# A change to a kernel

A Trainium2 kernel in Tile for eight cores. Each change is traced through the code before it is run; then its result is given, and at the end why.

## The inputs

From the reference program:

~~~python
D_MODEL = 2048
BATCH = 1
SEQ = 256
DEPTH = 1
N_META = 16
GRID_W = 64
C_HY = 1024
HY_ORDER = 2
HY_EMB = 33
HY_HID = 64
SHORT_K = 3
C_FN = 1024
FN_GROUPS = 4
C_NA = 1024
NA_HEADS = 16
NA_HEAD_DIM = C_NA // NA_HEADS
NA_KH_MAX = 8
NA_KW = 16
NA_QB = 16
NA_KU = 32
N_BRANCH = 3
EPS = 1e-6
NEG_INF = -1e30
SPLIT_SIZES = ((HY_ORDER + 1) * C_HY, C_HY, C_FN, C_FN, 3 * C_NA, C_NA, N_BRANCH * D_MODEL)
N_IN = sum(SPLIT_SIZES)
kernel_name = 'hybrid_hyena_fnet_natten_encoder'
_drawn_inputs = setup_float32
def setup_float32(seed: int = 0) -> dict:
    key = jax.random.key(0)
    ks = jax.random.split(key, 24)
    def nrm(k, shape, std):
        return std * jax.random.normal(k, shape, jnp.float32)
    L = SEQ + N_META
    decay0 = jnp.linspace(math.log(1e-2) / 1.5, math.log(1e-2) / 0.3, C_HY, dtype=jnp.float32)
    return {
        'x': nrm(ks[0], (BATCH, SEQ, D_MODEL), 1.0),
        'meta_tokens': nrm(ks[1], (N_META, D_MODEL), 1.0),
        'norm_g': 1.0 + nrm(ks[2], (DEPTH, D_MODEL), 0.02),
        'w_in': nrm(ks[3], (DEPTH, D_MODEL, N_IN), D_MODEL ** -0.5),
        'hy_conv_w': nrm(ks[4], (DEPTH, SHORT_K, (HY_ORDER + 1) * C_HY), SHORT_K ** -0.5),
        'hy_conv_b': nrm(ks[5], (DEPTH, (HY_ORDER + 1) * C_HY), 0.02),
        'hy_flt_w1': nrm(ks[6], (DEPTH, HY_EMB, HY_HID), HY_EMB ** -0.5),
        'hy_flt_b1': nrm(ks[7], (DEPTH, HY_HID), 0.1),
        'hy_flt_w2': nrm(ks[8], (DEPTH, HY_HID, HY_HID), HY_HID ** -0.5),
        'hy_flt_b2': nrm(ks[9], (DEPTH, HY_HID), 0.1),
        'hy_flt_w3': nrm(ks[10], (DEPTH, HY_HID, HY_HID), HY_HID ** -0.5),
        'hy_flt_b3': nrm(ks[11], (DEPTH, HY_HID), 0.1),
        'hy_flt_w4': nrm(ks[12], (DEPTH, HY_HID, HY_ORDER * 2 * C_HY), 0.5 * L ** -0.5),
        'hy_flt_freq': 1.0 + nrm(ks[13], (DEPTH, HY_HID), 0.1),
        'hy_decay': jnp.broadcast_to(decay0, (DEPTH, HY_ORDER, 2, C_HY)) + nrm(ks[14], (DEPTH, HY_ORDER, 2, C_HY), 0.1),
        'hy_skip': nrm(ks[15], (DEPTH, HY_ORDER, C_HY), 0.5),
        'na_rpb': nrm(ks[16], (DEPTH, NA_HEADS, 2 * NA_KH_MAX - 1, 2 * NA_KW - 1), 0.1),
        'na_meta_bias': nrm(ks[17], (DEPTH, NA_HEADS, N_META), 0.1),
        'w_branch_a': nrm(ks[18], (DEPTH, C_HY, D_MODEL), C_HY ** -0.5),
        'w_branch_b': nrm(ks[19], (DEPTH, C_FN, D_MODEL), C_FN ** -0.5),
        'w_branch_c': nrm(ks[20], (DEPTH, C_NA, D_MODEL), C_NA ** -0.5),
        'w_out': nrm(ks[21], (DEPTH, D_MODEL, D_MODEL), D_MODEL ** -0.5),
        'final_g': 1.0 + nrm(ks[22], (D_MODEL,), 0.02),
    }
def setup_float32(seed=0):
    import zlib
    import numpy as np
    out = dict(_drawn_inputs(seed))
    spreads = {}
    factors = {'norm_g': 4.802,
     'hy_conv_b': 3.776,
     'na_rpb': 50.936,
     'na_meta_bias': 173.157,
     'final_g': 22.656}
    for name, (base, spread) in spreads.items():
        noise = np.random.default_rng([zlib.crc32(name.encode()), seed]).standard_normal(out[name].shape)
        drawn = base * np.exp(spread * noise) if base else spread * noise
        out[name] = jnp.asarray(drawn.astype(out[name].dtype))
    for name, factor in factors.items():
        out[name] = (out[name] * factor).astype(out[name].dtype)
    return out
def setup_inputs():
    return {k: jnp.asarray(v).astype(jnp.bfloat16) for k, v in setup_float32(0).items()}
~~~

## The kernel

This version passes the check below. Lines that stand in the diff are not repeated here, as marked.

~~~python
import math
import ml_dtypes
import numpy as np
from concourse import bass, mybir
BF = mybir.dt.bfloat16
F32 = mybir.dt.float32
ACT = mybir.ActivationFunctionType
ALU = mybir.AluOpType
AX = mybir.AxisListType
L = 272
NM = 16
P = 128
ALL = ("core_a", "core_b", "hbm")
def input_shard_spec():
    return {
        "hy_decay": (None, None, None, ALL),
        "hy_skip": (None, None, ALL),
        "na_rpb": (None, ALL, None, None),
        "na_meta_bias": (None, ALL, None),
        "w_branch_a": (None, None, ALL),
        "w_branch_b": (None, None, ALL),
        "w_branch_c": (None, None, ALL),
        "w_out": (None, None, ALL),
        "final_g": (ALL,),
    }
def _bf(a):
    return np.ascontiguousarray(a.astype(np.float32).astype(ml_dtypes.bfloat16))
def _constants():
    pos = np.arange(L, dtype=np.float64)
    om = np.pi * (2 * np.arange(L, dtype=np.float64) + 1) / (2 * L)
    ang = pos[:, None] * om[None, :]
    fwd = np.stack([np.cos(ang), -np.sin(ang)], axis=1)
    inv = np.stack([np.cos(ang).T / L, -np.sin(ang).T / L], axis=1)
    a2 = 2 * np.pi * pos[:, None] * pos[None, NM:] / L
    seqm = np.stack([np.cos(a2), -np.sin(a2)], axis=1)
    c = np.arange(256, dtype=np.float64)
    ac = 2 * np.pi * c[:, None] * c[None, :] / 256
    s = 0.5 / math.sqrt(L * 256)
    chm = np.stack([np.cos(ac), np.sin(ac)], axis=1) * s
    chm = np.stack([chm[:, :, 0:128], chm[:, :, 128:256]], axis=0).reshape(2, 256, 256)
    f32 = np.float32
    t = np.linspace(0.0, 1.0, L, dtype=f32)
    bands = 16
    w = (2.0 * math.pi * np.arange(L, dtype=f32) / L)[:, None]
    f = np.linspace(1e-4, bands - 1, bands, dtype=f32)[None, :]
    feats = np.concatenate([t[:, None], np.cos(f * w), -np.sin(f * w)], axis=-1).T
    negt = np.zeros((128, 3), f32)
    for k in range(3):
        n = min(128, L - k * 128)
        negt[:n, k] = -t[k * 128:k * 128 + n]
    qc = np.arange(64)
    cs = np.clip(qc - 8, 0, 48)
    kc = np.arange(64)
    ok = (kc[None, :] >= cs[:, None]) & (kc[None, :] < cs[:, None] + 16)
    mask = np.where(ok, 0.0, -1e30)
    mask = np.concatenate([mask[::-1], mask[::-1]], axis=0)
    flip = np.zeros((128, 128))
    for b in (0, 64):
        flip[b + np.arange(64), b + 63 - np.arange(64)] = 1.0
    def main(m):
        n = m.shape[2]
        return _bf(m[:256].reshape(2, 128, 2, n).transpose(1, 0, 2, 3).reshape(128, 4, n))
    three = {}
# ... lines 64 to 76 stand in the diff
        tc.sbuf_pool(name="sb", bufs=1) as sb,
        tc.sbuf_pool(name="wk", bufs=2) as wk,
        tc.psum_pool(name="pz", bufs=2) as pz,
        tc.psum_pool(name="pt", bufs=2) as pt,
        tc.psum_pool(name="pm", bufs=4) as pm,
# ... lines 82 to 318 stand in the diff
            short_conv(px2, 2, x2, 16)
            pc = pm.tile([128, 3, 128], F32, name="pc", tag="mx")
            for m in range(3):
                for i in range(6):
                    k, c = i // 2, i % 2
                    n = 16 if k == 2 else 128
                    nc.tensor.matmul(pc[:, m, :], inv[0:n, k, c, m * 128:(m + 1) * 128], R1[0:n, c, k, :], start=(i == 0), stop=(i == 5))
            z2 = T((128, 3, 128), "z2")
            nc.vector.tensor_tensor(z2[:], pc[:], x1T[:], ALU.mult)
            phg = zproj("hg", 0, 16)
            sg = gate2(phg, "sg_a")
            xg = T((128, 256), "xg")
            nc.vector.scalar_tensor_tensor(xg[:], sg[:], 0.5, x2[:, 16:L], ALU.mult, ALU.mult)
            R2 = spectrum(z2, 1)
            pq = zproj("q", 0, 16)
            qT = T((128, 256), "qT")
            nc.scalar.activation(qT[:], pq[:, 16:L], ACT.Copy, scale=0.125)
            pk_ = zproj("k")
            kT = T((128, L), "kT")
            nc.vector.tensor_copy(kT[:], pk_[:])
            pya = pm.tile([128, 256], F32, name="pya", tag="mx")
            for i in range(6):
                k, c = i // 2, i % 2
# ... lines 342 to 361 stand in the diff
            for h in range(2):
                ptp = pt.tile([128, 3, 256], BF, name="ptp", tag="tp")
# ... lines 364 to 371 stand in the diff
                    sme = wk.tile([128, 1], F32, name="sme")
                    nc.scalar.activation(pe[:], ps[:], ACT.Exp, bias=nmx[:], accum_out=sme[:])
                    rs = wk.tile([128, 1], F32, name="rs")
                    nc.vector.reciprocal(rs[:], sme[:])
# ... lines 376 to 382 stand in the diff
            for h in range(2):
                for k in range(3):
# ... lines 385 to 401 stand in the diff
                for c in range(2):
                    nc.tensor.matmul(pa[0:n, :], fT[:, c, k * 128:k * 128 + n], chm[:, c, :], start=(c == 0), stop=(c == 1))
                nc.vector.tensor_copy(A[0:n, k, :], pa[0:n, :])
            pfg = zproj("fg", 0, 16)
            sgb = gate2(pfg, "sg_b")
            pyb = pm.tile([128, 256], F32, name="pyb", tag="mx")
            for i in range(6):
                k, c = i // 2, i % 2
# ... lines 410 to 462 stand in the diff
~~~

## The check

Each version is built for the chip and then run in the instruction-level simulator with its race detector on. The run must end, and the outputs must be finite and agree with the reference within bounds. A version can fail by a data race, a semaphore race, a deadlock, NaN or inf, wrong values, a read of memory that it has not written, or a refusal by the build. The simulator fills memory that was never written with NaN and refuses most reads of bytes that still belong to an earlier tile. Tile gives a tile its slot at its first write; tiles of one tag take their slots in the order in which the code first writes them, while other ready work may be reordered; a deadlock over slots is found when the kernel is built.

## Change 1, to the kernel above

~~~diff
--- before.py
+++ after.py
@@ -64,13 +64,17 @@
     for n, m in (("fwd", fwd), ("inv", inv), ("seqm", seqm)):
         three[n] = main(m)
         three[n + "_t"] = _bf(m[256:])
-    return dict(three, chm=_bf(chm), feats=_bf(feats),
-                negt=negt, mask=_bf(mask), flip=_bf(flip), ident=_bf(np.eye(128)))
+    blk = (np.arange(128)[:, None] // 4 == np.arange(128)[None, :] // 4).astype(f32)
+    fpad = np.zeros((128, L), f32)
+    fpad[:33] = feats
+    early = np.concatenate([np.concatenate([blk, negt, np.zeros((128, 1), f32)], 1).view(ml_dtypes.bfloat16),
+                            _bf(np.eye(128)), _bf(fpad)], axis=1)
+    late = np.concatenate([_bf(mask), _bf(flip)], axis=1)
+    return dict(three, chm=_bf(chm), early=np.ascontiguousarray(early).view(f32), late=np.ascontiguousarray(late))
 def kernel(tc, ins, outs):
     nc = tc.nc
     C = {k: nc.inline_tensor(v, name="cst_" + k) for k, v in _constants().items()}
     pid = nc.sync.partition_id()
-    pida = nc.scalar.partition_id()
     out = outs[0]
     win = ins["w_in"].rearrange("o (k p) n -> p (o k) n", p=128)
     with (
@@ -82,237 +86,278 @@
     ):
         def T(shape, name, dt=BF, tag=None):
             return sb.tile(list(shape), dt, name=name, tag=tag or name)
-        xt = [T((128, 2048), "x0"), T((128, 2048), "x1"), T((16, 2048), "xm")]
-        nc.sync.dma_start(out=xt[0][:], in_=ins["x"][0, 0:128, :])
-        nc.sync.dma_start(out=xt[1][:], in_=ins["x"][0, 128:256, :])
-        nc.sync.dma_start(out=xt[2][:], in_=ins["meta_tokens"][:, :])
-        ident = T((128, 128), "ident")
-        nc.scalar.dma_start(out=ident[:], in_=C["ident"][:, :])
-        sm = T((32, 128), "sm")
+        xm = T((64, 512), "xm")
+        nc.sync.dma_start(out=xm[:], in_=ins["meta_tokens"].rearrange("t (q c) -> (t q) c", q=4))
+        xs = T((128, 512), "xs")
+        nc.sync.dma_start(
+            out=xs[:], in_=ins["x"].rearrange("o (r t) (q c) -> (o r) (t q) c", t=32, q=4)[bass.ds(pid, 1), :, :]
+            .rearrange("r p c -> (r p) c"))
+        early = T((128, 332), "early", F32)
+        nc.scalar.dma_start(out=early[:], in_=C["early"][:, :])
+        blk = early[:, 0:128]
+        negt = early[:, 128:131]
+        ident = early[:].bitcast(BF)[:, 264:392]
+        feats = early[:].bitcast(BF)[0:33, 392:664]
+        gB = T((128, 512), "gB")
+        nc.sync.dma_start(out=gB[:], in_=bass.AP(ins["norm_g"], 0, [[0, 32], [512, 4], [1, 512]]))
+        wz = {}
+        def loadw(key, col, n):
+            t = T((128, 16, n), "wz_" + key)
+            nc.sync.dma_start(out=t[:], in_=win[:, :, bass.ds(col, n)])
+            wz[key] = t
+        loadw("ma", pid * 256 + 10240, 256)
+        sm = T((32, 64), "sm")
         nc.vector.memset(sm[:], 0.0)
-        nc.scalar.dma_start(out=sm[0:16, :], in_=ins["norm_g"].rearrange("o (k p) -> (o k) p", p=128))
-        nc.scalar.dma_start(
-            out=sm[16:25, :],
-            in_=ins["hy_conv_w"].rearrange("o t (b c) -> (o t b) c", c=1024)[:, bass.ds(pida * 128, 128)])
-        nc.scalar.dma_start(
-            out=sm[25:28, :],
-            in_=ins["hy_conv_b"].rearrange("o (b c) -> (o b) c", c=1024)[:, bass.ds(pida * 128, 128)])
         for i, n in enumerate(("hy_flt_b1", "hy_flt_b2", "hy_flt_b3", "hy_flt_freq")):
-            nc.gpsimd.dma_start(out=sm[28 + i:29 + i, 0:64], in_=ins[n][:, :])
-        feats = T((33, L), "feats")
-        nc.scalar.dma_start(out=feats[:], in_=C["feats"][:, :])
+            nc.scalar.dma_start(out=sm[i:1 + i, :], in_=ins[n][:, :])
         w1 = T((33, 64), "w1")
         nc.scalar.dma_start(out=w1[:], in_=ins["hy_flt_w1"][0, :, :])
         w2 = T((64, 64), "w2")
         nc.scalar.dma_start(out=w2[:], in_=ins["hy_flt_w2"][0, :, :])
         w3 = T((64, 64), "w3")
         nc.scalar.dma_start(out=w3[:], in_=ins["hy_flt_w3"][0, :, :])
-        w4 = T((64, 4, 128), "w4")
-        nc.scalar.dma_start(
-            out=w4[:],
-            in_=ins["hy_flt_w4"].rearrange("o h (q c) -> (o h) q c", c=1024)[:, :, bass.ds(pida * 128, 128)])
-        dec = T((128, 512), "dec")
-        nc.gpsimd.dma_start(
-            out=dec[:], in_=ins["hy_decay"].rearrange("a o d c -> a (o d c)")[0, :].partition_broadcast(128))
-        skip = T((1, 256), "skip")
-        nc.gpsimd.dma_start(out=skip[:], in_=ins["hy_skip"].rearrange("a o c -> a (o c)"))
-        negt = T((128, 3), "negt", F32)
-        nc.gpsimd.dma_start(out=negt[:], in_=C["negt"][:, :])
-        fwd = T((128, 3, 2, 384), "fwd")
-        inv = T((128, 3, 2, 384), "inv")
-        nc.gpsimd.memset(fwd[:, :, :, 272:384], 0.0)
-        nc.gpsimd.memset(inv[:, :, :, 272:384], 0.0)
-        seqm = T((128, 3, 2, 256), "seqm")
-        chm = T((128, 2, 256), "chm")
-        def load3(dst, name, n, eng):
-            eng.dma_start(out=dst[:, 0:2, :, 0:n].rearrange("p k c j -> p (k c) j"), in_=C[name][:, :, :])
-            eng.dma_start(out=dst[0:16, 2, :, 0:n], in_=C[name + "_t"][:, :, :])
-        mask = T((128, 64), "mask")
-        flip = T((128, 128), "flip")
-        rp = T((128, 2, 6, 64), "rp")
-        mbt = T((128, 2, 16), "mbt")
-        wz = {}
-        def loadw(key, col, n):
-            t = T((128, 16, n), "wz_" + key)
-            nc.sync.dma_start(out=t[:], in_=win[:, :, bass.ds(col, n)])
-            wz[key] = t
-        load3(fwd, "fwd", 272, nc.sync)
+        xn = [T((128, 17, 8, 16), "xn%d" % i) for i in range(2)]
+        xsn = [T((128, 2, 8, 16), "xsn%d" % i) for i in range(2)]
         ys = {b: T((128, 256), "ys_" + b) for b in "abc"}
         yg = {b: T((128, 8, 256), "yg_" + b) for b in "abc"}
-        ms = [T((128, 256), "ms%d" % i) for i in range(2)]
-        mg = [T((128, 8, 256), "mg%d" % i) for i in range(2)]
+        ms = [T((128, 256), "ms0"), T((128, 128), "ms1"), T((128, 128), "ms2")]
+        mg = [T((128, 8, 256), "mg0"), T((128, 8, 128), "mg1"), T((128, 8, 128), "mg2")]
         hs = [T((128, 130), "hs%d" % i, F32) for i in range(2)]
         hg = [T((128, 8, 130), "hg%d" % i, F32) for i in range(2)]
-        psm = pt.tile([128, 32], BF, name="psm", tag="tp")
-        nc.tensor.transpose(psm[:], sm[:], ident[0:32, 0:32])
-        smT = T((128, 32), "smT", F32)
-        nc.vector.tensor_copy(smT[:], psm[:])
-        fq = T((64, 1), "fq", F32)
-        nc.vector.tensor_scalar(fq[:], smT[0:64, 31:32], 1.0 / (2.0 * math.pi), None, ALU.mult)
-        mhalf = T((128, 3), "mhalf", F32)
+        mhalf = T((128, 2), "mhalf", F32)
         nc.vector.memset(mhalf[:], -0.5)
-        ssq = T((128, 3), "ssq", F32)
+        ssq = T((128, 2), "ssq", F32)
         nc.vector.memset(ssq[:], 1.0)
-        junk = T((128, 2048), "junk", tag="wz_ng")
-        junk2 = T((128, 2048), "junk2", tag="wz_fg")
-        nc.scalar.activation(junk[:], xt[0][:], ACT.Square, accum_out=ssq[:, 0:1])
-        nc.vector.scalar_tensor_tensor(junk2[:], xt[1][:], 1.0, xt[1][:], ALU.mult, ALU.mult, accum_out=ssq[:, 1:2])
-        nc.scalar.activation(junk[0:16, :], xt[2][:], ACT.Square, accum_out=ssq[0:16, 2:3])
-        ms_ = T((128, 3), "msq", F32)
-        nc.vector.tensor_scalar(ms_[:], ssq[:], 1.0 / 2048.0, 1e-6, ALU.mult, ALU.add)
-        rstd = T((128, 3), "rstd", F32)
-        nc.gpsimd.tensor_tensor(rstd[:], ms_[:], mhalf[:], ALU.pow)
-        for i in range(3):
-            n = 16 if i == 2 else 128
-            nc.vector.tensor_scalar(xt[i][:], xt[i][:], rstd[0:n, i:i + 1], None, ALU.mult)
-        xnT = T((128, 16, L), "xnT")
-        for g in range(8):
-            p = pt.tile([128, 2, L], BF, name="ptx", tag="tp")
+        junk = T((128, 512), "junk")
+        xg = T((128, 512), "xg")
+        xmg = T((64, 512), "xmg")
+        nc.vector.scalar_tensor_tensor(junk[0:64, :], xm[:], 1.0, xm[:], ALU.mult, ALU.mult, accum_out=ssq[0:64, 1:2])
+        nc.vector.scalar_tensor_tensor(junk[:], xs[:], 1.0, xs[:], ALU.mult, ALU.mult, accum_out=ssq[:, 0:1])
+        pss = pt.tile([128, 2], F32, name="pss", tag="tp")
+        nc.tensor.matmul(pss[:], blk, ssq[:], start=True, stop=True)
+        nc.vector.tensor_tensor(xmg[:], xm[:], gB[0:64, :], ALU.mult)
+        msq = T((128, 2), "msq", F32)
+        nc.vector.tensor_scalar(msq[:], pss[:], 1.0 / 2048.0, 1e-6, ALU.mult, ALU.add)
+        rstd = T((128, 2), "rstd", F32)
+        nc.gpsimd.tensor_tensor(rstd[:], msq[:], mhalf[:], ALU.pow)
+        nc.vector.tensor_tensor(xg[:], xs[:], gB[:], ALU.mult)
+        nc.vector.tensor_scalar(xg[:], xg[:], rstd[:, 0:1], None, ALU.mult)
+        nc.vector.tensor_scalar(xmg[:], xmg[:], rstd[0:64, 1:2], None, ALU.mult)
+        for h in range(2):
+            p = pt.tile([128, 2, 128], BF, name="ptx", tag="tp")
             for j in range(2):
-                k = 2 * g + j
-                nc.tensor.transpose(p[:, j, 16:144], xt[0][:, k * 128:(k + 1) * 128], ident[:])
-                nc.tensor.transpose(p[:, j, 144:272], xt[1][:, k * 128:(k + 1) * 128], ident[:])
-                nc.tensor.transpose(p[:, j, 0:16], xt[2][:, k * 128:(k + 1) * 128], ident[0:16, 0:16])
-            if g % 2 == 0:
-                nc.vector.tensor_tensor(
-                    xnT[:, 2 * g:2 * g + 2, :], p[:],
-                    smT[:, 2 * g:2 * g + 2].unsqueeze(2).broadcast_to([128, 2, L]), ALU.mult)
-            else:
-                for j in range(2):
-                    nc.scalar.activation(xnT[:, 2 * g + j, :], p[:, j, :], ACT.Copy, scale=smT[:, 2 * g + j:2 * g + j + 1])
-        MAGIC = 12582912.0
-        hprev = feats
-        for i, w in enumerate((w1, w2, w3)):
-            ph = pm.tile([64, L], F32, name="ph", tag="mx")
-            nc.tensor.matmul(ph[:], w[:], hprev[:], start=True, stop=True)
-            u_ = wk.tile([64, L], F32, name="mlp_u")
-            nc.vector.tensor_scalar(u_[:], ph[:], smT[0:64, 28 + i:29 + i], fq[:], ALU.add, ALU.mult)
-            r_ = wk.tile([64, L], F32, name="mlp_r")
-            nc.vector.tensor_scalar(r_[:], u_[:], MAGIC, MAGIC, ALU.add, ALU.subtract)
-            nc.vector.tensor_tensor(u_[:], u_[:], r_[:], ALU.subtract)
-            h_ = wk.tile([64, L], BF, name="mlp_h")
-            nc.scalar.activation(h_[:], u_[:], ACT.Sin, scale=6.2831845)
-            hprev = h_
-        ad = T((128, 512), "ad", F32)
-        nc.vector.scalar_tensor_tensor(ad[:], dec[:], -1.0, dec[:], ALU.mult, ALU.max)
-        kk = T((128, 3, 4, 128), "kk")
-        ksum = T((128, 3, 2, 128), "ksum")
-        kdif = T((128, 3, 2, 128), "kdif")
-        for k in range(3):
-            n = 16 if k == 2 else 128
-            pk = pm.tile([128, 512], F32, name="pk", tag="mx")
-            nc.tensor.matmul(pk[0:n, :], hprev[:, k * 128:k * 128 + n], w4[:].rearrange("h q c -> h (q c)"), start=True, stop=True)
-            ex = wk.tile([128, 512], F32, name="ex")
-            nc.scalar.activation(ex[0:n, :], ad[0:n, :], ACT.Exp, scale=negt[0:n, k:k + 1])
-            nc.vector.tensor_tensor(kk[0:n, k, :, :].rearrange("p q c -> p (q c)"), pk[0:n, :], ex[0:n, :], ALU.mult)
-            if k == 0:
-                nc.vector.tensor_copy(
-                    kk[0:1, 0, :, :].rearrange("p (o d) c -> p o d c", d=2)[:, :, 1, :],
-                    skip[:].rearrange("p (o c) -> p o c", o=2))
-            kv = kk[0:n, k, :, :].rearrange("p (o d) c -> p o d c", d=2)
-            nc.gpsimd.tensor_tensor(ksum[0:n, k, :, :], kv[:, :, 0, :], kv[:, :, 1, :], ALU.add)
-            nc.gpsimd.tensor_tensor(kdif[0:n, k, :, :], kv[:, :, 1, :], kv[:, :, 0, :], ALU.subtract)
-        Kf = T((128, 2, 2, 3, 128), "Kf")
-        for m in range(3):
-            pK = pm.tile([128, 2, 256], F32, name="pK", tag="mx")
-            for c in range(2):
-                src = ksum if c == 0 else kdif
-                for k in range(3):
-                    n = 16 if k == 2 else 128
-                    nc.tensor.matmul(
-                        pK[:, c, :], fwd[0:n, k, c, m * 128:(m + 1) * 128],
-                        src[0:n, k, :, :].rearrange("p o c -> p (o c)"), start=(k == 0), stop=(k == 2))
-            nc.scalar.activation(Kf[:, 0, :, m, :], pK[:, 0, :].rearrange("p (o c) -> p o c", o=2), ACT.Copy)
-            nc.vector.tensor_copy(Kf[:, 1, :, m, :], pK[:, 1, :].rearrange("p (o c) -> p o c", o=2))
-        loadw("u", pid * 128, 128)
-        loadw("x1", pid * 128 + 1024, 128)
-        load3(inv, "inv", 272, nc.sync)
-        loadw("x2", pid * 128 + 2048, 128)
-        loadw("hg", pid * 128 + 3072, 128)
-        loadw("q", pid * 128 + 6144, 128)
-        loadw("k", pid * 128 + 7168, 128)
-        loadw("v", pid * 128 + 8192, 128)
-        nc.sync.dma_start(out=mask[:], in_=C["mask"][:, :])
-        nc.sync.dma_start(out=flip[:], in_=C["flip"][:, :])
+                nc.tensor.transpose(p[:, j, :], xg[:, (2 * h + j) * 128:(2 * h + j + 1) * 128], ident)
+            for j in range(2):
+                dst = xsn[h][:, :, 4 * j:4 * j + 4, :]
+                src = p[:, j, :].rearrange("p (s t q) -> p s q t", s=2, q=4)
+                if j == 0:
+                    nc.vector.tensor_copy(dst, src)
+                else:
+                    nc.scalar.activation(dst, src, ACT.Copy)
+        pmt = pt.tile([128, 4, 64], BF, name="pmt", tag="tp")
+        for j in range(4):
+            nc.tensor.transpose(pmt[:, j, :], xmg[:, j * 128:(j + 1) * 128], ident[0:64, 0:64])
         for h in range(2):
-            for lo in range(2):
-                nc.sync.dma_start(
-                    out=rp[64 * lo:64 * lo + 64, h, :, :],
-                    in_=bass.AP(ins["na_rpb"], h * 465 + (5 - lo) * 31 - 48, [[1, 64], [31, 6], [1, 64]]))
-        nc.sync.dma_start(
-            out=mbt[:].rearrange("p h m -> p (h m)"),
-            in_=ins["na_meta_bias"].rearrange("a h m -> a (h m)")[0, :].partition_broadcast(128))
-        loadw("ng", pid * 128 + 9216, 128)
-        loadw("fn", (pid // 2) * 256 + 4096, 256)
-        load3(seqm, "seqm", 256, nc.sync)
-        nc.sync.dma_start(out=chm[:], in_=C["chm"].rearrange("h (k p) n -> h p k n", p=128)[bass.ds(pid % 2, 1), :, :, :].rearrange("h p k n -> (h p) k n"))
-        loadw("fg", pid * 128 + 5120, 128)
-        loadw("mc", pid * 256 + 10240 + 4096, 256)
-        loadw("mb", pid * 256 + 10240 + 2048, 256)
-        loadw("ma", pid * 256 + 10240, 256)
-        def zproj(key, c0=0, lo=0):
-            p = pz.tile([128, L], F32, name="pzt", tag="z")
-            w = wz[key]
-            for k in range(16):
-                nc.tensor.matmul(p[:, lo:L], w[:, k, c0:c0 + 128], xnT[:, k, lo:L], start=(k == 0), stop=(k == 15))
-            return p
-        def short_conv(p, b, o, lo):
-            cw = lambda t: smT[:, 16 + 3 * t + b:17 + 3 * t + b]
-            acc = wk.tile([128, L], F32, name="cacc")
-            nc.scalar.activation(acc[:, lo:L], p[:, lo:L], ACT.Identity, bias=smT[:, 25 + b:26 + b], scale=cw(1))
-            a = max(lo, 1)
-            nc.vector.scalar_tensor_tensor(acc[:, a:L], p[:, a - 1:L - 1], cw(0), acc[:, a:L], ALU.mult, ALU.add)
-            nc.vector.scalar_tensor_tensor(o[:, lo:L - 1], p[:, lo + 1:L], cw(2), acc[:, lo:L - 1], ALU.mult, ALU.add)
-            nc.vector.tensor_copy(o[:, L - 1:L], acc[:, L - 1:L])
-        def gate2(p, name):
-            th = wk.tile([128, 256], F32, name="gth")
-            nc.scalar.activation(th[:], p[:, 16:L], ACT.Tanh, scale=0.5)
-            g = T((128, 256), name)
-            nc.vector.scalar_tensor_tensor(g[:], th[:], 1.0, p[:, 16:L], ALU.add, ALU.mult)
-            return g
-        upad = T((128, 384), "upad")
-        x1pad = T((128, 384), "x1pad")
-        nc.gpsimd.memset(upad[:, 272:384], 0.0)
-        nc.gpsimd.memset(x1pad[:, 272:384], 0.0)
-        def to_tok(src, name):
-            p = pt.tile([128, 3, 128], BF, name="ptt", tag="tp")
+            nc.vector.tensor_copy(
+                xn[h][:, 0, :, :].rearrange("p (j q) t -> p j q t", q=4),
+                pmt[:, 2 * h:2 * h + 2, :].rearrange("p j (t q) -> p j q t", q=4))
+        load_order = mybir.EngineType.SP, mybir.EngineType.Pool
+        groups = [list(range(8))]
+        recvs = [xn[0][:, 1:17], xn[1][:, 1:17]] + [t[:] for t in (yg["a"], yg["b"], yg["c"], *mg, *hg)]
+        with (
+            tc.manual_schedule(engines=set(load_order)),
+            tc.collective(replica_groups=groups, shared_outs=recvs, sems=10) as cc,
+        ):
+            def gather(dst, src, i):
+                inc = cc.remote_dma_broadcast_einops(dst, src, remote_sem=cc.sems[i], repeat="R p f -> S p R f")
+                cc.wait_inc(cc.sems[i], inc, acquire=[dst])
+            for h in range(2):
+                gather(xn[h][:, 1:17].rearrange("p (r s) k t -> p r (s k t)", r=8),
+                       xsn[h][:].rearrange("p s k t -> p (s k t)"), 8 + h)
+            wz["u"] = T((128, 16, 128), "wz_u")
+            nc.gpsimd.memset(wz["u"][0:1, 0, 0:1], 0.0)
+            dec = T((128, 512), "dec")
+            nc.gpsimd.dma_start(
+                out=dec[:], in_=ins["hy_decay"].rearrange("a o d c -> a (o d c)")[0, :].partition_broadcast(128))
+            skip = T((1, 256), "skip")
+            nc.gpsimd.dma_start(out=skip[:], in_=ins["hy_skip"].rearrange("a o c -> a (o c)"))
+            fwd = T((128, 3, 2, 384), "fwd")
+            inv = T((128, 3, 2, 384), "inv")
+            nc.gpsimd.memset(fwd[:, :, :, 272:384], 0.0)
+            nc.gpsimd.memset(inv[:, :, :, 272:384], 0.0)
+            upad = T((128, 384), "upad")
+            x1pad = T((128, 384), "x1pad")
+            nc.gpsimd.memset(upad[:, 272:384], 0.0)
+            nc.gpsimd.memset(x1pad[:, 272:384], 0.0)
+            def load3(dst, name, n):
+                nc.sync.dma_start(out=dst[:, 0:2, :, 0:n].rearrange("p k c j -> p (k c) j"), in_=C[name][:, :, :])
+                nc.sync.dma_start(out=dst[0:16, 2, :, 0:n], in_=C[name + "_t"][:, :, :])
+            nc.sync.dma_start(out=wz["u"][:], in_=win[:, :, bass.ds(pid * 128, 128)])
+            w4 = T((64, 4, 128), "w4")
+            nc.sync.dma_start(
+                out=w4[:],
+                in_=ins["hy_flt_w4"].rearrange("o h (q c) -> (o h) q c", c=1024)[:, :, bass.ds(pid * 128, 128)])
+            cv = T((12, 128), "cv")
+            nc.sync.dma_start(
+                out=cv[0:9, :],
+                in_=ins["hy_conv_w"].rearrange("o t (b c) -> (o t b) c", c=1024)[:, bass.ds(pid * 128, 128)])
+            nc.sync.dma_start(
+                out=cv[9:12, :],
+                in_=ins["hy_conv_b"].rearrange("o (b c) -> (o b) c", c=1024)[:, bass.ds(pid * 128, 128)])
+            loadw("mc", pid * 256 + 10240 + 4096, 256)
+            loadw("x1", pid * 128 + 1024, 128)
+            load3(fwd, "fwd", 272)
+            loadw("x2", pid * 128 + 2048, 128)
+            load3(inv, "inv", 272)
+            loadw("hg", pid * 128 + 3072, 128)
+            loadw("q", pid * 128 + 6144, 128)
+            loadw("k", pid * 128 + 7168, 128)
+            late = T((128, 192), "late")
+            nc.sync.dma_start(out=late[:], in_=C["late"][:, :])
+            mask = late[:, 0:64]
+            flip = late[:, 64:192]
+            rp = T((128, 2, 6, 64), "rp")
+            for h in range(2):
+                for lo in range(2):
+                    nc.sync.dma_start(
+                        out=rp[64 * lo:64 * lo + 64, h, :, :],
+                        in_=bass.AP(ins["na_rpb"], h * 465 + (5 - lo) * 31 - 48, [[1, 64], [31, 6], [1, 64]]))
+            mbt = T((128, 2, 16), "mbt")
+            nc.sync.dma_start(
+                out=mbt[:].rearrange("p h m -> p (h m)"),
+                in_=ins["na_meta_bias"].rearrange("a h m -> a (h m)")[0, :].partition_broadcast(128))
+            loadw("v", pid * 128 + 8192, 128)
+            loadw("ng", pid * 128 + 9216, 128)
+            loadw("fn", (pid // 2) * 256 + 4096, 256)
+            seqm = T((128, 3, 2, 256), "seqm")
+            load3(seqm, "seqm", 256)
+            chm = T((128, 2, 256), "chm")
+            nc.sync.dma_start(out=chm[:], in_=C["chm"].rearrange("h (k p) n -> h p k n", p=128)[bass.ds(pid % 2, 1), :, :, :].rearrange("h p k n -> (h p) k n"))
+            loadw("fg", pid * 128 + 5120, 128)
+            loadw("mb", pid * 256 + 10240 + 2048, 256)
+            wb = {b: T((128, 8, 256), "wb_" + b) for b in "acb"}
+            for b in "acb":
+                nc.sync.dma_start(out=wb[b][:], in_=ins["w_branch_" + b].rearrange("o (k p) n -> p (o k) n", p=128))
+            psm = pt.tile([64, 32], BF, name="psm", tag="tp")
+            nc.tensor.transpose(psm[:], sm[:], ident[0:32, 0:32])
+            fb = T((64, 32), "fb", F32)
+            nc.vector.tensor_copy(fb[:], psm[:])
+            fq = T((64, 1), "fq", F32)
+            nc.vector.tensor_scalar(fq[:], fb[:, 3:4], 1.0 / (2.0 * math.pi), None, ALU.mult)
+            MAGIC = 12582912.0
+            hprev = feats
+            for i, w in enumerate((w1, w2, w3)):
+                ph = pm.tile([64, L], F32, name="ph", tag="mx")
+                nc.tensor.matmul(ph[:], w[:], hprev, start=True, stop=True)
+                u_ = T((64, L), "mlp_u%d" % i, F32, tag="mlp_u")
+                nc.vector.tensor_scalar(u_[:], ph[:], fb[:, i:1 + i], fq[:], ALU.add, ALU.mult)
+                r_ = T((64, L), "mlp_r%d" % i, F32, tag="mlp_r")
+                nc.vector.tensor_scalar(r_[:], u_[:], MAGIC, MAGIC, ALU.add, ALU.subtract)
+                nc.vector.tensor_tensor(u_[:], u_[:], r_[:], ALU.subtract)
+                h_ = wk.tile([64, L], BF, name="mlp_h")
+                nc.scalar.activation(h_[:], u_[:], ACT.Sin, scale=6.2831845)
+                hprev = h_[:]
+            ad = T((128, 512), "ad", F32)
+            nc.vector.scalar_tensor_tensor(ad[:], dec[:], -1.0, dec[:], ALU.mult, ALU.max)
+            kk = T((128, 3, 4, 128), "kk")
+            ksum = T((128, 3, 2, 128), "ksum")
+            kdif = T((128, 3, 2, 128), "kdif")
             for k in range(3):
-                nc.tensor.transpose(p[:, k, :], src[:, k * 128:(k + 1) * 128], ident[:])
-            t = T((128, 3, 128), name)
-            nc.scalar.activation(t[:], p[:], ACT.Copy)
-            return t
-        def spectrum(v, o):
-            V = wk.tile([128, 2, 384], BF, name="Vs")
-            for c in range(2):
-                pv = pm.tile([128, 3, 128], F32, name="pv", tag="mx")
-                for m in range(3):
+                n = 16 if k == 2 else 128
+                pk = pm.tile([128, 512], F32, name="pk", tag="mx")
+                nc.tensor.matmul(pk[0:n, :], hprev[:, k * 128:k * 128 + n], w4[:].rearrange("h q c -> h (q c)"), start=True, stop=True)
+                ex = wk.tile([128, 512], F32, name="ex")
+                nc.scalar.activation(ex[0:n, :], ad[0:n, :], ACT.Exp, scale=negt[0:n, k:k + 1])
+                nc.vector.tensor_tensor(kk[0:n, k, :, :].rearrange("p q c -> p (q c)"), pk[0:n, :], ex[0:n, :], ALU.mult)
+                if k == 0:
+                    nc.vector.tensor_copy(
+                        kk[0:1, 0, :, :].rearrange("p (o d) c -> p o d c", d=2)[:, :, 1, :],
+                        skip[:].rearrange("p (o c) -> p o c", o=2))
+                kv = kk[0:n, k, :, :].rearrange("p (o d) c -> p o d c", d=2)
+                nc.gpsimd.tensor_tensor(ksum[0:n, k, :, :], kv[:, :, 0, :], kv[:, :, 1, :], ALU.add)
+                nc.gpsimd.tensor_tensor(kdif[0:n, k, :, :], kv[:, :, 1, :], kv[:, :, 0, :], ALU.subtract)
+            Kf = T((128, 2, 2, 3, 128), "Kf")
+            for m in range(3):
+                pK = pm.tile([128, 2, 256], F32, name="pK", tag="mx")
+                for c in range(2):
+                    src = ksum if c == 0 else kdif
                     for k in range(3):
                         n = 16 if k == 2 else 128
-                        nc.tensor.matmul(pv[:, m, :], fwd[0:n, k, c, m * 128:(m + 1) * 128], v[0:n, k, :], start=(k == 0), stop=(k == 2))
-                nc.scalar.activation(V[:, c, :], pv[:].rearrange("p a b -> p (a b)"), ACT.Copy)
-            t1 = wk.tile([128, 2, 384], BF, name="sp1")
-            t2 = wk.tile([128, 2, 384], BF, name="sp2")
-            kr = Kf[:, 0, o, :, :].rearrange("p a b -> p (a b)").unsqueeze(1).broadcast_to([128, 2, 384])
-            ki = Kf[:, 1, o, :, :].rearrange("p a b -> p (a b)").unsqueeze(1).broadcast_to([128, 2, 384])
-            nc.vector.tensor_tensor(t1[:], V[:], kr, ALU.mult)
-            nc.vector.tensor_tensor(t2[:], V[:], ki, ALU.mult)
-            R = wk.tile([128, 2, 3, 128], BF, name="spR")
-            Rf = R[:].rearrange("p c a b -> p c (a b)")
-            nc.vector.tensor_tensor(Rf[:, 0, :], t1[:, 0, :], t2[:, 1, :], ALU.add)
-            nc.vector.tensor_tensor(Rf[:, 1, :], t1[:, 1, :], t2[:, 0, :], ALU.subtract)
-            return R
-        groups = [list(range(8))]
-        recvs = [yg["a"], yg["b"], yg["c"], mg[0], mg[1], hg[0], hg[1]]
-        with tc.collective(replica_groups=groups, shared_outs=[t[:] for t in recvs], sems=7) as cc:
-            def gather(dst, src, i):
-                inc = cc.remote_dma_broadcast_einops(dst[:], src[:], remote_sem=cc.sems[i], repeat="R p f -> S p R f")
-                cc.wait_inc(cc.sems[i], inc, acquire=[dst[:]])
+                        nc.tensor.matmul(
+                            pK[:, c, :], fwd[0:n, k, c, m * 128:(m + 1) * 128],
+                            src[0:n, k, :, :].rearrange("p o c -> p (o c)"), start=(k == 0), stop=(k == 2))
+                nc.scalar.activation(Kf[:, 0, :, m, :], pK[:, 0, :].rearrange("p (o c) -> p o c", o=2), ACT.Copy)
+                nc.vector.tensor_copy(Kf[:, 1, :, m, :], pK[:, 1, :].rearrange("p (o c) -> p o c", o=2))
+            def zproj(key, c0=0, lo=0):
+                p = pz.tile([128, L], F32, name="pzt", tag="z")
+                w = wz[key]
+                for i in range(16):
+                    h, j, q = i // 8, (i // 4) % 2, i % 4
+                    nc.tensor.matmul(
+                        p[:, lo:L].rearrange("p (s t) -> p s t", t=16), w[:, 4 * q + 2 * h + j, c0:c0 + 128],
+                        xn[h][:, lo // 16:17, 4 * j + q, :], start=(i == 0), stop=(i == 15))
+                return p
+            def short_conv(p, b, o, lo):
+                cw = lambda t: cvT[:, 3 * t + b:1 + 3 * t + b]
+                acc = wk.tile([128, L], F32, name="cacc")
+                nc.scalar.activation(acc[:, lo:L], p[:, lo:L], ACT.Identity, bias=cvT[:, 9 + b:10 + b], scale=cw(1))
+                a = max(lo, 1)
+                nc.vector.scalar_tensor_tensor(acc[:, a:L], p[:, a - 1:L - 1], cw(0), acc[:, a:L], ALU.mult, ALU.add)
+                nc.vector.scalar_tensor_tensor(o[:, lo:L - 1], p[:, lo + 1:L], cw(2), acc[:, lo:L - 1], ALU.mult, ALU.add)
+                nc.vector.tensor_copy(o[:, L - 1:L], acc[:, L - 1:L])
+            def gate2(p, name):
+                th = wk.tile([128, 256], F32, name="gth")
+                nc.scalar.activation(th[:], p[:, 16:L], ACT.Tanh, scale=0.5)
+                g = T((128, 256), name)
+                nc.vector.scalar_tensor_tensor(g[:], th[:], 1.0, p[:, 16:L], ALU.add, ALU.mult)
+                return g
+            def to_tok(src, name):
+                p = pt.tile([128, 3, 128], BF, name="ptt", tag="tp")
+                for k in range(3):
+                    nc.tensor.transpose(p[:, k, :], src[:, k * 128:(k + 1) * 128], ident)
+                t = T((128, 3, 128), name)
+                nc.scalar.activation(t[:], p[:], ACT.Copy)
+                return t
+            def spectrum(v, o):
+                V = wk.tile([128, 2, 384], BF, name="Vs")
+                for c in range(2):
+                    pv = pm.tile([128, 3, 128], F32, name="pv", tag="mx")
+                    for m in range(3):
+                        for k in range(3):
+                            n = 16 if k == 2 else 128
+                            nc.tensor.matmul(pv[:, m, :], fwd[0:n, k, c, m * 128:(m + 1) * 128], v[0:n, k, :], start=(k == 0), stop=(k == 2))
+                    nc.scalar.activation(V[:, c, :], pv[:].rearrange("p a b -> p (a b)"), ACT.Copy)
+                t1 = wk.tile([128, 2, 384], BF, name="sp1")
+                t2 = wk.tile([128, 2, 384], BF, name="sp2")
+                kr = Kf[:, 0, o, :, :].rearrange("p a b -> p (a b)").unsqueeze(1).broadcast_to([128, 2, 384])
+                ki = Kf[:, 1, o, :, :].rearrange("p a b -> p (a b)").unsqueeze(1).broadcast_to([128, 2, 384])
+                nc.vector.tensor_tensor(t1[:], V[:], kr, ALU.mult)
+                nc.vector.tensor_tensor(t2[:], V[:], ki, ALU.mult)
+                R = wk.tile([128, 2, 3, 128], BF, name="spR")
+                Rf = R[:].rearrange("p c a b -> p c (a b)")
+                nc.vector.tensor_tensor(Rf[:, 0, :], t1[:, 0, :], t2[:, 1, :], ALU.add)
+                nc.vector.tensor_tensor(Rf[:, 1, :], t1[:, 1, :], t2[:, 0, :], ALU.subtract)
+                return R
+            tg = {}
+            def merge_gate(b, m):
+                p = zproj("m" + b, m * 128, 16)
+                t = T((128, 256), "tg_%s%d" % (b, m))
+                nc.scalar.activation(t[:], p[:, 16:L], ACT.Tanh, scale=0.5)
+                tg[b, m] = t
+            merge_gate("a", 0)
+            merge_gate("a", 1)
+            pcv = pt.tile([128, 12], BF, name="pcv", tag="tp")
+            nc.tensor.transpose(pcv[:], cv[:], ident[0:12, 0:12])
+            cvT = T((128, 12), "cvT", F32)
+            nc.vector.tensor_copy(cvT[:], pcv[:])
             pu = zproj("u")
             short_conv(pu, 0, upad, 0)
             uT = to_tok(upad, "uT")
+            merge_gate("c", 0)
             px1 = zproj("x1")
             short_conv(px1, 1, x1pad, 0)
             x1T = to_tok(x1pad, "x1T")
+            merge_gate("c", 1)
             R1 = spectrum(uT, 0)
             px2 = zproj("x2")
             x2 = T((128, L), "x2c")
@@ -342,20 +387,20 @@
                 n = 16 if k == 2 else 128
                 nc.tensor.matmul(pya[:], R2[0:n, c, k, :], inv[0:n, k, c, 16:272], start=(i == 0), stop=(i == 5))
             nc.vector.tensor_tensor(ys["a"][:], pya[:], xg[:], ALU.mult)
-            gather(yg["a"], ys["a"], 0)
+            gather(yg["a"][:], ys["a"][:], 0)
             pv_ = zproj("v")
             vT = T((128, L), "vT")
             nc.scalar.activation(vT[:], pv_[:], ACT.Copy)
             ptv = pt.tile([128, 3, 128], BF, name="ptv", tag="tp")
             for k in range(3):
                 n = 16 if k == 2 else 128
-                nc.tensor.transpose(ptv[0:n, k, :], vT[:, k * 128:k * 128 + n], ident[:])
+                nc.tensor.transpose(ptv[0:n, k, :], vT[:, k * 128:k * 128 + n], ident)
             V = T((128, 3, 128), "Vtok")
             nc.vector.tensor_copy(V[:, 0:2, :], ptv[:, 0:2, :])
             nc.vector.tensor_copy(V[0:16, 2, :], ptv[0:16, 2, :])
             nc.gpsimd.tensor_tensor(
                 rp[:].rearrange("p h j c -> p (h j) c"), rp[:].rearrange("p h j c -> p (h j) c"),
-                mask[:].unsqueeze(1).broadcast_to([128, 12, 64]), ALU.add)
+                mask.unsqueeze(1).broadcast_to([128, 12, 64]), ALU.add)
             png = zproj("ng", 0, 16)
             sgc = gate2(png, "sg_c")
             PT = T((128, 2, 3, 256), "PT")
@@ -364,8 +409,8 @@
                 for t in range(2):
                     ps = pm.tile([128, L], F32, name="ps", tag="mx")
                     nc.tensor.matmul(ps[:], qT[64 * h:64 * h + 64, t * 128:(t + 1) * 128], kT[64 * h:64 * h + 64, :], start=True, stop=False)
-                    nc.tensor.matmul(ps[:, 16:L], flip[:], rp[:, h, 2 - 2 * t:6 - 2 * t, :].rearrange("p j c -> p (j c)"), start=False, stop=False)
-                    nc.tensor.matmul(ps[:, 0:16], ident[:], mbt[:, h, :], start=False, stop=True)
+                    nc.tensor.matmul(ps[:, 16:L], flip, rp[:, h, 2 - 2 * t:6 - 2 * t, :].rearrange("p j c -> p (j c)"), start=False, stop=False)
+                    nc.tensor.matmul(ps[:, 0:16], ident, mbt[:, h, :], start=False, stop=True)
                     nmx = wk.tile([128, 1], F32, name="nmx")
                     nc.vector.tensor_reduce(nmx[:], ps[:], axis=AX.X, op=ALU.max, negate=True)
                     pe = wk.tile([128, L], BF, name="pe")
@@ -376,7 +421,7 @@
                     nc.vector.tensor_scalar(pe[:], pe[:], rs[:], None, ALU.mult)
                     for k in range(3):
                         n = 16 if k == 2 else 128
-                        nc.tensor.transpose(ptp[0:n, k, t * 128:(t + 1) * 128], pe[:, k * 128:k * 128 + n], ident[:])
+                        nc.tensor.transpose(ptp[0:n, k, t * 128:(t + 1) * 128], pe[:, k * 128:k * 128 + n], ident)
                 nc.scalar.activation(PT[:, h, 0:2, :], ptp[:, 0:2, :], ACT.Copy)
                 nc.vector.tensor_copy(PT[0:16, h, 2, :], ptp[0:16, 2, :])
             po = pm.tile([128, 256], F32, name="po", tag="mx")
@@ -385,17 +430,18 @@
                     n = 16 if k == 2 else 128
                     nc.tensor.matmul(po[64 * h:64 * h + 64, :], V[0:n, k, 64 * h:64 * h + 64], PT[0:n, h, k, :], start=(k == 0), stop=(k == 2))
             nc.vector.scalar_tensor_tensor(ys["c"][:], po[:], 0.5, sgc[:], ALU.mult, ALU.mult)
-            gather(yg["c"], ys["c"], 1)
-            wb = {}
-            for b in "cba":
-                wb[b] = T((128, 8, 256), "wb_" + b, tag={"c": "wz_u", "b": "wz_x1", "a": "wz_x2"}[b])
-            for b in "cba":
-                nc.sync.dma_start(out=wb[b][:], in_=ins["w_branch_" + b].rearrange("o (k p) n -> p (o k) n", p=128))
-            fT = T((128, 2, L), "fT")
+            gather(yg["c"][:], ys["c"][:], 1)
+            wo = T((128, 16, 256), "wo", tag="wz_ma")
+            nc.sync.dma_start(out=wo[:], in_=ins["w_out"].rearrange("o (k p) n -> p (o k) n", p=128))
+            xres = T((128, 2, 256), "xres", tag="xg")
+            nc.sync.dma_start(out=xres[:], in_=ins["x"].rearrange("o (t p) n -> p (o t) n", p=128)[:, :, bass.ds(pid * 256, 256)])
+            fg = T((128, 256), "fgain", tag="junk")
+            nc.sync.dma_start(out=fg[:], in_=ins["final_g"][:].partition_broadcast(128))
+            fT = T((128, 2, L), "fT", tag="xs")
             for c in range(2):
                 pf = zproj("fn", c * 128)
                 nc.scalar.activation(fT[:, c, :], pf[:], ACT.Copy)
-            A = T((128, 3, 256), "A")
+            A = T((128, 3, 256), "A", tag="gB")
             for k in range(3):
                 n = 16 if k == 2 else 128
                 pa = pm.tile([128, 256], F32, name="pa", tag="mx")
@@ -410,53 +456,53 @@
                 n = 16 if k == 2 else 128
                 nc.tensor.matmul(pyb[:], A[0:n, k, c * 128:(c + 1) * 128], seqm[0:n, k, c, :], start=(i == 0), stop=(i == 5))
             nc.vector.tensor_tensor(ys["b"][:], pyb[:], sgb[:], ALU.mult)
-            gather(yg["b"], ys["b"], 2)
-            wo = T((128, 16, 256), "wo", tag="wz_fn")
-            nc.sync.dma_start(out=wo[:], in_=ins["w_out"].rearrange("o (k p) n -> p (o k) n", p=128))
-            xres = T((128, 2, 256), "xres")
-            nc.sync.dma_start(out=xres[:], in_=ins["x"].rearrange("o (t p) n -> p (o t) n", p=128)[:, :, bass.ds(pid * 256, 256)])
-            fg = T((128, 256), "fgain")
-            nc.sync.dma_start(out=fg[:], in_=ins["final_g"][:].partition_broadcast(128))
-            tg = {}
-            for b in "acb":
-                for m in range(2):
-                    p = zproj("m" + b, m * 128, 16)
-                    t = T((128, 256), "tg_%s%d" % (b, m))
-                    nc.scalar.activation(t[:], p[:, 16:L], ACT.Tanh, scale=0.5)
-                    tg[b, m] = t
-            for m in range(2):
+            gather(yg["b"][:], ys["b"][:], 2)
+            merge_gate("b", 0)
+            merge_gate("b", 1)
+            def branches(m, t0, n, dst):
                 acc = None
                 for b in "acb":
-                    p = pm.tile([128, 256], F32, name="pb", tag="mx")
+                    p = pm.tile([128, n], F32, name="pb", tag="mx")
                     for r in range(8):
-                        nc.tensor.matmul(p[:], wb[b][:, r, m * 128:(m + 1) * 128], yg[b][:, r, :], start=(r == 0), stop=(r == 7))
-                    t = wk.tile([128, 256], F32, name="mt_" + b)
-                    nc.vector.scalar_tensor_tensor(t[:], tg[b, m][:], 1.0, p[:], ALU.add, ALU.mult)
+                        nc.tensor.matmul(p[:], wb[b][:, r, m * 128:(m + 1) * 128], yg[b][:, r, t0:t0 + n], start=(r == 0), stop=(r == 7))
+                    t = wk.tile([128, 256], F32, name="mt_" + b)[:, 0:n]
+                    nc.vector.scalar_tensor_tensor(t, tg[b, m][:, t0:t0 + n], 1.0, p[:], ALU.add, ALU.mult)
                     if acc is None:
                         acc = t
                     elif b == "c":
-                        nc.vector.tensor_tensor(acc[:], acc[:], t[:], ALU.add)
+                        nc.vector.tensor_tensor(acc, acc, t, ALU.add)
                     else:
-                        nc.vector.tensor_tensor(ms[m][:], acc[:], t[:], ALU.add)
-                gather(mg[m], ms[m], 3 + m)
+                        nc.vector.tensor_tensor(dst[:], acc, t, ALU.add)
+            branches(0, 0, 256, ms[0])
+            gather(mg[0][:], ms[0][:], 3)
+            branches(1, 0, 128, ms[1])
+            gather(mg[1][:], ms[1][:], 4)
+            branches(1, 128, 128, ms[2])
+            gather(mg[2][:], ms[2][:], 5)
+            po_ = [pm.tile([128, 256], F32, name="pout%d" % t, tag="mx") for t in range(2)]
             for t in range(2):
-                p = pm.tile([128, 256], F32, name="pout", tag="mx")
-                for m in range(2):
-                    for r in range(8):
-                        nc.tensor.matmul(p[:], mg[m][:, r, t * 128:(t + 1) * 128], wo[:, 2 * r + m, :], start=(m == 0 and r == 0), stop=(m == 1 and r == 7))
+                for r in range(8):
+                    nc.tensor.matmul(po_[t][:], mg[0][:, r, t * 128:(t + 1) * 128], wo[:, 2 * r, :], start=(r == 0), stop=False)
+            for t in range(2):
+                for r in range(8):
+                    nc.tensor.matmul(po_[t][:], mg[1 + t][:, r, :], wo[:, 2 * r + 1, :], start=False, stop=(r == 7))
                 hf = wk.tile([128, 256], F32, name="hf")
-                nc.vector.scalar_tensor_tensor(hf[:], p[:], 0.5, xres[:, t, :], ALU.mult, ALU.add)
+                nc.vector.scalar_tensor_tensor(hf[:], po_[t][:], 0.5, xres[:, t, :], ALU.mult, ALU.add)
                 jk = wk.tile([128, 256], BF, name="jk")
                 nc.scalar.activation(jk[:], hf[:], ACT.Square, accum_out=hs[t][:, 128:129])
                 nc.vector.tensor_tensor(hs[t][:].bitcast(BF)[:, 0:256], hf[:], fg[:], ALU.mult)
                 nc.vector.memset(hs[t][:, 129:130], 0.0)
-                gather(hg[t], hs[t], 5 + t)
+                gather(hg[t][:], hs[t][:], 6 + t)
             for t in range(2):
                 tot = wk.tile([128, 1], F32, name="tot")
                 nc.vector.tensor_reduce(tot[:], hg[t][:, :, 128], axis=AX.X, op=ALU.add)
                 nc.vector.tensor_scalar(tot[:], tot[:], 1.0 / 2048.0, 1e-6, ALU.mult, ALU.add)
                 fr = wk.tile([128, 1], F32, name="fr")
                 nc.gpsimd.tensor_tensor(fr[:], tot[:], mhalf[:, 0:1], ALU.pow)
-                o = T((128, 8, 256), "o%d" % t, tag="x%d" % t)
-                nc.vector.tensor_scalar(o[:], hg[t][:].bitcast(BF)[:, :, 0:256], fr[:], None, ALU.mult)
-                nc.sync.dma_start(out=out[0, t * 128:(t + 1) * 128, :], in_=o[:].rearrange("p r c -> p (r c)"))
+                hb = hg[t][:].bitcast(BF)
+                oa = T((128, 5, 256), "oa%d" % t, tag=("wz_u", "wz_x1")[t])
+                nc.vector.tensor_scalar(oa[:], hb[:, 0:5, 0:256], fr[:], None, ALU.mult)
+                nc.sync.dma_start(out=out[0, t * 128:(t + 1) * 128, 0:1280], in_=oa[:].rearrange("p r c -> p (r c)"))
+                ob = T((128, 3, 256), "ob%d" % t, tag=("wz_x2", "wz_hg")[t])
+                nc.scalar.activation(ob[:], hb[:, 5:8, 0:256], ACT.Copy, scale=fr[:])
+                nc.scalar.dma_start(out=out[0, t * 128:(t + 1) * 128, 1280:2048], in_=ob[:].rearrange("p r c -> p (r c)"))
~~~

### Trace

1. The hunks in order.
 - Constants: `blk`, `negt`, the identity and `feats` are packed into `early`; `mask` and `flip` into `late`.
 - Head: each core normalises 32 tokens plus the meta tokens. New or reshaped tiles include `xm`, `xs`, `gB`, `xg`, `xmg`, `xsn`, `xn`, and `pss`, `ptx`, `pmt` in tag `tp`.
 - Collective: it opens early with 10 semaphores and 10 receive areas, under `manual_schedule` for SP and Pool. All loads move inside it.
 - `cv`/`cvT` replace `smT`; `zproj` reads `xn`.
 - `merge_gate` calls are spread out; `wb` gets its own tags; `wo`, `xres`, `fg`, `fT`, `A` reuse `wz_ma`, `xg`, `junk`, `xs`, `gB`.
 - Tail: `branches`, three `mg` gathers, two open `pout` groups, split output.

2. Do the packed offsets agree? `early` holds 128+3+1 = 132 fp32, which is 264 bf16, then 128, then 272: 664 bf16 = 332 fp32. The tile is `(128, 332)`, `ident` is 264:392, `feats` is `[0:33, 392:664]`, and `negt` is fp32 columns 128:131. `late` is 64+128 = 192. All match.

3. Does the token split land right? `xs` row p = 4t+q holds columns 512q..512q+511 of token 32·pid+t. `gB` has source dims 32, 4, 512 with steps 0, 512, 1, so row p carries gain chunk q. That is 128 rows of 512 on both sides; the destination is written as two dims, and the element order agrees. `blk` is one where p//4 agrees, so `pss` row p is the whole token's sum. `ssq` is set to 1.0 first, so rows 64..127 of column 1 are finite. The fp32 matmul writes fp32 PSUM, and Pool's `pow` reads `msq` and `mhalf`, both SBUF.

4. Are the features ordered as `zproj` expects? Transposing chunk 2h+j puts feature 512q+128(2h+j)+partition at column 4t+q. The copy view `"p (s t q) -> p s q t"` stores it at `xsn[h][:, s, 4j+q, t]`. `zproj` takes i=0: h=0,j=0,q=0, weight row 0; i=6: h=0,j=1,q=2, row 9, which is 512·2+128 = 1152 = 9·128; i=15: h=1,j=1,q=3, row 15. All 16 rows appear once. With lo=0 the moving view is 17×16 = 272 columns; with lo=16 it is 256. The meta slot 0 comes from `pmt` by the same rule.

5. Is `xn` written before it is read? Slot 0 is written by VectorE; slots 1..16 by the gathers, destination `p r (s k t)` with r=8 and 2·8·16 = 256 per rank, equal to the source's 256. Core r lands in slots 1+2r and 2+2r, tokens 32r..32r+31. `wait_inc(..., acquire=[dst])` places the arrival ahead of the matmuls, and the local and remote parts are disjoint bytes.

6. Do two gathers share a semaphore? Indices used are 8, 9, 0, 1, 2, 3, 4, 5, 6, 7: ten, each once, with `sems=10`. Receive areas count 2+3+3+2 = 10. No increment can meet another's wait. The destinations are used once each, so a fast peer cannot overwrite live data.

7. Can the fixed SP and Pool orders deadlock with slot reuse? Candidates on SP: `wo` needs `wz_ma` freed by `merge_gate("a", ...)`, written earlier; `xres` needs the second `xg`, read by the `ys["a"]` product, earlier; `fg` needs `junk`, freed in the head. The Pool memset of `wz["u"]` follows the `xn` gathers and precedes its SP load; the gathers depend only on head work. Each wait looks back in program order, and all cores issue gathers in the same order. What `manual_schedule` does beyond order is not printed, but no forward wait is seen.

8. Are reused tags large enough and free of stale reads? `xg` holds 1024, 512, 1024 bytes. `xs` grows to 1088 for `fT`, `gB` to 1536 for `A`, whose last block uses 16 rows on write and read. `oa` (2560) sits in `wz_u` or `wz_x1` (4096), `ob` (1536) in `wz_x2` or `wz_hg`. All old readers of the `wz_` tags are projections that finish long before.

9. Does SBUF still fit? The `sb` sum, padded to 32 bytes: the head through `rstd` is 59,072. `wz_u`, `dec`, `skip`, `fwd`, `inv`, pads, `w4`, `cv` bring 76,736. The other weights, `late`, `rp`, `mbt`, `seqm`, `chm` bring 140,160; `wb` 152,448. The filter tiles through `Kf` bring 166,048; `tg`, `cvT`, and the branch tiles bring 179,008. `wk` is 16,160 per buffer, 32,320 for two. The total is 211,328. The Trainium skill's SBUF page leaves about 208 KiB, 212,992, after the descriptor scratch, so about 1.6 KiB remains. That is tight; `mlp_u` and `mlp_r` moved to the single-buffer pool keep it under.

10. PSUM: 2+2+4 = 8 banks, unchanged. `ptx` is read by VectorE (j=0) and ScalarE (j=1). The Trainium skill's PSUM page says two such reads of one bank at once raise a collision; both reads are of one tile, and Tile serialises same-bank pairs of two engines within a tensor. The two `pout` tiles are separate `mx` slots, hence separate banks, so neither `start` clears the other's bits. Four slots hold them, and the earlier `pb` tiles are freed by their VectorE reads.

11. The tail. `po_[t]` starts with `mg[0]` rows and `wo[:, 2*r, :]`, then adds `mg[1 + t][:, r, :]` with `wo[:, 2*r + 1, :]`, stopping at r=7: 16 products per tile. `mg[1]` is tokens 0..127 and `mg[2]` 128..255, as `branches` filled them. Output columns 0:1280 and 1280:2048 are disjoint across SP and ScalarE, 5·256 and 3·256.

12. Small operands. `cv` rows 0..8 and 9..11 are both loaded; `cvT` index 3t+b and 9+b match them. `sm` rows 0..3 become `fb` columns 0..3, with frequency at 3. `hprev` is now a view in all uses, and `ident`, `mask`, `flip` lose their `[:]` wherever used.

13. Weighing: no step found a fault. The riskiest new access is the remote write into `xn[h][:, 1:17]` beside the local slot 0, closed by `cc.wait_inc(cc.sems[i], inc, acquire=[dst])` on its own semaphore. Residual doubt lies in the narrow SBUF margin and the build's view of `gB` and the manual schedule. The forecast is a pass.

Verdict before the run: it passes the check (chance of passing: 75 in 100).

### Result

The version passed the check.

## Why change 1 passed

A near version produced NaN or inf:

~~~text
concourse.bass_interp.WorkerFailure: Worker process crashed during simulation: 1 (exit code 1), 2 (exit code 1), 3 (exit code 1), 4 (exit code 1), 5 (exit code 1), 6 (exit code 1), 7 (exit code 1), 8 (exit code 1)
Worker 1 raised bass_rust.NonfiniteError: cst_early has 2 nan elements, 0.00235316265060241%
(The other workers' errors are in this exception's `raised`, and on stderr.)
~~~

From that version to this one:

~~~diff
--- before.py
+++ after.py
@@ -71,5 +71,5 @@
                             _bf(np.eye(128)), _bf(fpad)], axis=1)
     late = np.concatenate([_bf(mask), _bf(flip)], axis=1)
-    return dict(three, chm=_bf(chm), early=np.ascontiguousarray(early), late=np.ascontiguousarray(late))
+    return dict(three, chm=_bf(chm), early=np.ascontiguousarray(early).view(f32), late=np.ascontiguousarray(late))
 def kernel(tc, ins, outs):
     nc = tc.nc
@@ -93,10 +93,10 @@
             out=xs[:], in_=ins["x"].rearrange("o (r t) (q c) -> (o r) (t q) c", t=32, q=4)[bass.ds(pid, 1), :, :]
             .rearrange("r p c -> (r p) c"))
-        early = T((128, 664), "early")
+        early = T((128, 332), "early", F32)
         nc.scalar.dma_start(out=early[:], in_=C["early"][:, :])
-        blk = early[:, 0:264].bitcast(F32)[:, 0:128]
-        negt = early[:, 0:264].bitcast(F32)[:, 128:131]
-        ident = early[:, 264:392]
-        feats = early[0:33, 392:664]
+        blk = early[:, 0:128]
+        negt = early[:, 128:131]
+        ident = early[:].bitcast(BF)[:, 264:392]
+        feats = early[:].bitcast(BF)[0:33, 392:664]
         gB = T((128, 512), "gB")
         nc.sync.dma_start(out=gB[:], in_=bass.AP(ins["norm_g"], 0, [[0, 32], [512, 4], [1, 512]]))
~~~

The near version broke at the packed constant. `early` joins fp32 `blk`, `negt` and a zero column with bf16 identity and filter features. The message rejects non-finite elements of `cst_early`, so the array must be finite in the dtype of the view that reads it; the load reads `C["early"][:, :]` with no bitcast, so here that is the dtype it is declared with.

The near version left it bf16, splitting each fp32 word into two halves. Its shape is 128 × 664 = 84,992 elements, and 2 / 84,992 is the printed 0.00235 %. `blk` holds only 0 and 1, whose halves are finite, and the spare column is zero. The bf16 part is finite as written. So the two elements must be low halves of `negt`, the fractions -k/271, that happen to spell bf16 NaN; which two is not printed.

`.view(f32)` closes it. `blk` and `negt` are then read as written, and the identity and features pair into fp32 words whose upper half is a bf16 value of magnitude at most 1, so no NaN exponent appears. `T((128, 332), "early", F32)` and `early[:].bitcast(BF)[:, 264:392]` keep the same bytes at the same offsets, so TensorE still gets a bf16 `ident`.

The semaphores (indices 0 to 9, once each) and the SBUF total, 211,328 of about 212,800 bytes, also hold.

On a chip. No chip run of this version is shown, and a pass in the simulator leaves that open.

The trace in hindsight. The forecast was right. Steps 4 to 6, 9 and 11 carried it: feature order, remote arrivals, space and the output groups all recount correctly.

Step 2 checked the offsets of `early` but not whether each word is finite in the dtype through which the load reads it, the one risk the near run exposes; step 13 named the remote write into `xn` as riskiest instead.

Step 1 is false in "All loads move inside it": `xm`, `xs`, `early`, `gB`, the `ma` weights, the `sm` rows and `w1` to `w3` are loaded before the collective opens. Its "`cv`/`cvT` replace `smT`" is true only of the convolution columns: `gB` takes over the norm gain and `fb` the filter biases and frequency, as steps 3 and 12 show.

The result settles, for build and simulator, the doubts left in step 13 about the narrow SBUF margin, the `gB` view and the manual schedule. Step 7 partly rested on unprinted `manual_schedule` behaviour.

To carry over. When fp32 and bf16 constants are packed into one inline tensor, check that every element that an instruction or a DMA reads is finite in the dtype of the view that reads it (the declared dtype where the read takes no bitcast), as well as that the byte offsets match, because this simulator rejects NaN patterns in the dtype of that view.
